# A change to a kernel

A Trainium2 kernel in raw Bass. Each change is traced through the code before it is run; then its result is given, and at the end why.

## The inputs

From the reference program:

~~~python
D_MODEL = 1024
BATCH = 1
SEQ = 512
DEPTH = 2
N_MIXERS = 2
N_A = (DEPTH + 1) // 2
N_B = DEPTH // 2
A_HEADS = 16
A_KV_HEADS = 4
A_GROUP = A_HEADS // A_KV_HEADS
A_HEAD_DIM = 64
A_QKV = A_HEADS * A_HEAD_DIM + 2 * A_KV_HEADS * A_HEAD_DIM
WINDOW = 128
BLK = 128
B_HEADS = 16
Q_LORA = 384
KV_LORA = 256
NOPE_DIM = 64
ROPE_DIM = 32
V_DIM = 64
B_IN = Q_LORA + KV_LORA + ROPE_DIM
ROPE_THETA = 10000.0
D_FF = int(math.ceil(8 * D_MODEL / 3 / 256) * 256)
EPS = 1e-6
NEG = -1e30
kernel_name = "hybrid_swa_sink_alibi_mla_swiglu_encoder"
_drawn_inputs = setup_inputs
def setup_inputs(seed: int = 0) -> dict:
    key = jax.random.key(seed)
    ks = jax.random.split(key, 20)
    def w(k, shape, fan_in):
        return jax.random.normal(k, shape, jnp.float32) * (fan_in ** -0.5)
    def gain(k, shape):
        return 1.0 + 0.02 * jax.random.normal(k, shape, jnp.float32)
    x = jax.random.normal(ks[0], (BATCH, SEQ, D_MODEL), jnp.float32)
    offset = jax.random.randint(ks[1], (BATCH, 1), 0, 1024, dtype=jnp.int32)
    positions = offset + jnp.arange(SEQ, dtype=jnp.int32)[None, :]
    return {
        "x": x,
        "positions": positions,
        "norm_mix": gain(ks[2], (DEPTH, D_MODEL)),
        "norm_ffn": gain(ks[3], (DEPTH, D_MODEL)),
        "a_w_qkv": w(ks[4], (N_A, D_MODEL, A_QKV), D_MODEL),
        "a_sink": 0.5 * jax.random.normal(ks[5], (N_A, A_HEADS), jnp.float32),
        "a_w_o": w(ks[6], (N_A, A_HEADS * A_HEAD_DIM, D_MODEL), A_HEADS * A_HEAD_DIM),
        "b_w_in": w(ks[7], (N_B, D_MODEL, B_IN), D_MODEL),
        "b_g_q": gain(ks[8], (N_B, Q_LORA)),
        "b_g_kv": gain(ks[9], (N_B, KV_LORA)),
        "b_w_uq": w(ks[10], (N_B, Q_LORA, B_HEADS * (NOPE_DIM + ROPE_DIM)), Q_LORA),
        "b_w_ukv": w(ks[11], (N_B, KV_LORA, B_HEADS * (NOPE_DIM + V_DIM)), KV_LORA),
        "b_w_o": w(ks[12], (N_B, B_HEADS * V_DIM, D_MODEL), B_HEADS * V_DIM),
        "ffn_w_gu": w(ks[13], (DEPTH, D_MODEL, 2 * D_FF), D_MODEL),
        "ffn_w_down": w(ks[14], (DEPTH, D_FF, D_MODEL), D_FF),
        "final_norm": gain(ks[15], (D_MODEL,)),
    }
def setup_inputs(seed=0):
    import zlib
    import numpy as np
    out = dict(_drawn_inputs(seed))
    spreads = {}
    factors = {'norm_mix': 5.948,
     'norm_ffn': 2.866,
     'a_sink': 5.193,
     'b_g_q': 8.0,
     'b_g_kv': 8.0,
     'final_norm': 2.86}
    for name, (base, spread) in spreads.items():
        noise = np.random.default_rng([zlib.crc32(name.encode()), seed]).standard_normal(out[name].shape)
        drawn = base * np.exp(spread * noise) if base else spread * noise
        out[name] = __import__('jax').numpy.asarray(drawn.astype(out[name].dtype))
    for name, factor in factors.items():
        out[name] = (out[name] * factor).astype(out[name].dtype)
    return out
~~~

## The kernel

This version passes the check below. Parts that the changes do not touch are left out, as marked.

~~~python
from contextlib import ExitStack
import numpy as np
import concourse.bass as bass
from concourse import mybir
F32 = mybir.dt.float32
F32R = mybir.dt.float32r
I32 = mybir.dt.int32
ALU = mybir.AluOpType
ACT = mybir.ActivationFunctionType
AX_X = mybir.AxisListType.X
P = 128
D = 1024
KD = D // P
T = 512
# ... lines 15 to 18 left out
HD = 64
WINDOW = 128
QL, KVL, ROPE, NOPE = 384, 256, 32, 64
B_IN = QL + KVL + ROPE
QK = NOPE + ROPE
DFF = 2816
FB = DFF // P
HALF = FB // 2
EPS = 1e-6
MASKED = -1e36
SLOT = HALF * P
# ... lines 30 to 38 left out
W_COLS = KD * P
# ... lines 40 to 42 left out
W_UKV = KVL // P * HG * 2 * HD
U_K, U_WOA = 0, 2
U_FFN0 = U_WOA + KD
U_B = U_FFN0 + C_FFN
U_WOB = U_B + 4 * GROUPS
U_FFN1 = U_WOB + KD
# ... lines 49 to 64 left out
B_PROJ_K = [[4, 6], [12, 13], [20, 21], [28, 29]]
B_PROJ_V = [[5, 7], [15, 17], [23, 25], [30, 31]]
# ... lines 67 to 78 left out
FFN_UNITS = FB - 2
UNITS_0 = HALF - 2
HK, HT = KD // 2, T // 2
QUART = HK * P
RAW_LAYER = FFN_UNITS + 2 * KD
def unit_of(layer, j):
    return FFN_UNITS * layer + j - 2
def raw_unit(layer, j):
    return RAW_LAYER * layer + (j - 2 if j < HALF else j - 2 + KD)
# ... lines 88 to 96 left out
def landed(c2):
    return 16 * (c2 + 1 - (KD if 2 * c2 >= C_LAT else 0))
# ... lines 99 to 106 left out
def build(nc, x, positions, norm_mix, norm_ffn, a_w_qkv, a_sink, a_w_o, b_w_in, b_g_q, b_g_kv,
          b_w_uq, b_w_ukv, b_w_o, ffn_w_gu, ffn_w_down, final_norm, out):
    ctx = ExitStack()
    with ctx:
# ... lines 111 to 119 left out
        def region(start, specs):
            tiles, at = [], start
            for name, shape, dtype in specs:
                t, at = tile_at(name, shape, dtype, at)
                tiles.append(t)
            return tiles
# ... lines 126 to 132 left out
        scratch = place["at"]
        place["at"] += scratch_size
        w_raw = [tile(f"w_raw{s}", [P, SLOT]) for s in range(2)]
# ... lines 136 to 139 left out
        rs_t = tile("rs_t", [P, T])
# ... lines 141 to 155 left out
        w_start = scratch + scratch_size
# ... lines 157 to 182 left out
        f_hi, f_lo, gate_up, gate_s, t_lo, raw_0, m1_u3 = region(ot_start, [
            ("f_hi", [P, HALF, T], F32R), ("f_lo", [P, HALF, T], F32R),
            ("gate_up", [P, 2, T], F32), ("gate_s", [P, T], F32),
            ("t_lo", [P, 4, HK, HT], F32R), ("raw_0", [P, 4 * QUART], F32), ("m1_u3", [P, T], F32)])
        gate_t, hid = gate_up[:, 0, :], gate_up[:, 1, :]
        (u2_m5,) = region(scratch + 46208, [("u2_m5", [P, T], F32)])
        t_hi, raw_1, s12 = region(scratch + 63488, [
# ... lines 190 to 197 stand in the diff
            ("h_fin", [P, 2, T], F32), ("g_fin", [P, KD, P], F32)])
        (out_n,) = region(x_start, [("out_n", [P, NT, D], F32)])
        bq_hi, bq_lo, bk_hi, bk_lo = region(x_start, [
            ("bq_hi", [P, HG, T], F32R), ("bq_lo", [P, HG, T], F32R),
            ("bk_hi", [P, HG, T], F32R), ("bk_lo", [P, HG, T], F32R)])
        cq_hi, cq_lo, ckv_hi, ckv_lo, q_n, bv, o_tmp, o_sum, s_b, bpt_hi, bpt_lo, rope_a = region(scratch, [
# ... lines 204 to 213 left out
        banks = [ctx.enter_context(nc.psum_tensor(f"bank{i}", [P, T], F32)) for i in range(8)]
        lat_banks = [banks[b] for b in (0, 1, 2, 0, 1, 2, 2, 5)]
        first_q_banks = [banks[b] for b in (3, 6, 7, 1)]
        def sem(name):
            return ctx.enter_context(nc.semaphore(name))
# ... lines 219 to 240 left out
        w_in = [sem(f"w_in{i}") for i in range(2)]
        w_hi_ready = sem("w_hi_ready")
        w_ready = sem("w_ready")
        w_used = sem("w_used")
# ... lines 245 to 252 left out
        proj_free = sem("proj_free")
# ... lines 254 to 298 left out
        krope_turned = sem("krope_turned")
        krope_copied = sem("krope_copied")
        krope_hi = sem("krope_hi")
# ... lines 302 to 308 stand in the diff
        raw_in = [sem(f"raw_in{i}") for i in range(2)]
        xg_ready = sem("xg_ready")
        t13_ready = sem("t13_ready")
        t2_ready = sem("t2_ready")
        t4_ready = sem("t4_ready")
        t_hi_ready = sem("t_hi_ready")
        t_ready = sem("t_ready")
# ... lines 316 to 324 stand in the diff
        m_read = sem("m_read")
        c_ready = sem("c_ready")
        gate_ready = sem("gate_ready")
        hid_ready = sem("hid_ready")
# ... lines 329 to 336 left out
        def f(ap):
            return ap.bitcast(F32)
# ... lines 339 to 346 left out
        g3_hi, g3_lo = (t[:, 0:HK, HT:T].rearrange("p k (w n) -> p k w n", w=2) for t in (x_hi, x_lo))
        G_HI = (w_hi[0][:, 0:2 * QUART], g1_hi[:], w_hi[1][:, 0:QUART], g3_hi)
# ... lines 349 to 357 stand in the diff
                self.block_sem, self.block_base = block_sem, block_base
                self.sq, self.ss = tiles
                self.sums, self.o_index = sums, o_index
        K_ORDER = [6, 7, 4, 5, 0, 1, 2, 3]
        LAST = KD - 1
        T_HALVES = (slice(0, T // 2), slice(T // 2, T))
        OUT_HALVES = (slice(0, D // 2), slice(D // 2, D))
        LAST_BANKS, LAST_TURNS = (7, 6), (4, 2)
# ... lines 366 to 381 left out
        norms = [
# ... lines 383 to 390 left out
        gu_v = [ffn_w_gu[i].rearrange("(k p) (j n) -> p k j n", p=P, n=P) for i in range(2)]
# ... lines 392 to 397 left out
        def _(sp):
            def load(c2, s, src, cols):
                if not (isinstance(c2, int) and c2 == 0):
                    wait(sp, w_ready, 2 * c2 + s - 1)
                dst = w_raw[s][:, 0:src.shape[1] * cols].rearrange("p (k n) -> p k n", n=cols)
# ... lines 403 to 421 left out
            with nc.allow_non_contiguous_dma(reason="gains by partition"):
                sp.dma_start(g_q[:], b_g_q[0].rearrange("(k p) -> p k", p=P)).then_inc(small_in, 16)
                sp.dma_start(g_kv[:], b_g_kv[0].rearrange("(k p) -> p k", p=P)).then_inc(small_in, 16)
            for m in range(2):
                for src, dst, made, count in ((ks_hi, kx_hi, kp_hi_ready, GROUPS), (ks_lo, kx_lo, ks_ready, 1)):
                    sp.wait_ge(made, count * (m + 1))
                    for half in range(2):
                        there, here = slice((1 - half) * HD, (2 - half) * HD), slice(half * HD, (half + 1) * HD)
                        sp.dma_start(f(dst[there, m, :]), f(src[here, m, :])).then_inc(kx_in[m], 16)
# ... lines 431 to 437 left out
            def load_raw(layer, c0, r, cols, *parts):
                if r >= 2:
                    past = r - 2
                    at = past % RAW_LAYER
# ... lines 442 to 448 stand in the diff
                for i, src in enumerate(parts):
                    dst = raw_slot[r % 2][:, i * cols:(i + 1) * cols].rearrange("p (k n) -> p k n", n=P)
                    sp.dma_start(dst, src).then_inc(raw_in[r % 2], 16)
# ... lines 452 to 465 stand in the diff
                load(c0 // 2 + 1, 0, gu_v[layer][:, :, 1, :], P)
                load(c0 // 2 + 1, 1, gu_v[layer][:, :, FB + 1, :], P)
# ... lines 468 to 476 stand in the diff
            load_wo(0, C_WOA)
            sp.wait_ge(w_used, C_WOA + 1)
            with nc.allow_non_contiguous_dma(reason="positions by partition"):
                sp.dma_start(pos_r[:], positions[0].rearrange("(t p) -> p t", p=P)).then_inc(pos_in, 16)
# ... lines 481 to 487 left out
            sp.wait_ge(w_used, C_WOB + 1)
# ... lines 489 to 492 left out
            for t in range(2):
                sp.wait_ge(out_ready[t], 1)
                sp.dma_start(ov[:, t, :], out_n[:, t, :]).then_inc(out_sent, 16)
            for piece, cols in enumerate(OUT_HALVES):
                for t in (2, 3):
                    sp.wait_ge(out_ready[t % 2], 2 + piece)
                    sp.dma_start(ov[:, t, cols], out_n[:, t, cols]).then_inc(out_sent, 16)
            sp.wait_ge(out_sent, 16 * (2 + 4))
        @block.gpsimd
        def _(pool):
            def w_split_hi(c2, s, cols, kv=False):
                wait(pool, w_in[s], landed(c2))
                if not (isinstance(c2, int) and c2 == 0):
                    wait(pool, w_used, 2 * c2 + s - 1)
                pool.tensor_scalar(split_part(w_hi, s, cols, kv), raw_part(s, cols, kv), 1.0, 1.0, ALU.mult, ALU.mult) \
                    .then_inc(w_hi_ready, 1)
# ... lines 509 to 598 left out
            for b in range(A_BLOCKS):
# ... lines 600 to 648 left out
                if b == 0:
                    w_split_hi(C_Q // 2, 1, W_COLS)
            a_o_split(A_BLOCKS - 3)
            third_hi(C_WOA)
            a_o_split(A_BLOCKS - 2)
# ... lines 654 to 662 stand in the diff
                for m in range(KD):
# ... lines 664 to 671 stand in the diff
                pool.wait_ge(raw_in[r % 2], raw_landed(r))
                if m < 2:
                    pool.wait_ge(m_done, 7 * last + (2, 6)[m])
                pool.wait_ge(w_used, b - 1)
                pool.tensor_scalar(w_hi[m % 2][:, 0:cols], raw_slot[r % 2][:, 0:cols], 1.0, 1.0, ALU.mult, ALU.mult) \
                    .then_inc(w_hi_ready, 1)
# ... lines 678 to 721 stand in the diff
                    elif half and layer == 0:
                        w_split_hi(C_LAT // 2, m % 2, W_LAT)
                    if m == 3 and mid is not None:
                        mid()
                    if n is None:
# ... lines 727 to 729 left out
                    else:
                        first = T_HALVES[0]
                        pool.wait_ge(sq_ready, n.base + LAST + 1)
                        pool.wait_ge(ss_ready, n.base + LAST)
                        pool.tensor_tensor(n.ss[:, first], n.ss[:, first], n.sq[:, 1, first], ALU.add).then_inc(ss_ready, 1)
# ... lines 735 to 869 left out
        def _(act):
# ... lines 871 to 927 left out
            def a_v_hi(t):
# ... lines 929 to 932 left out
                bank = banks[6 - t % 2][:, t // 2 * GROUPS * HD:(t // 2 + 1) * GROUPS * HD]
                act.activation(av[:, t, :, 0:HD], bank.rearrange("p (g d) -> p g d", g=GROUPS), ACT.Copy,
                               scale=rs_n[:, 2 * t:2 * t + 1]).then_inc(v_hi_ready, 1)
# ... lines 936 to 1030 left out
            def scaled(n, p):
                q = 4 * (n.number // 2) + p
                if q:
                    act.wait_ge(t4_ready, q)
                act.activation(m1_u3[:], h[:, p, :], ACT.Copy, scale=gains[:, n.gain, p, :])
# ... lines 1036 to 1049 stand in the diff
                act.wait_ge(raw_in[r % 2], raw_landed(r))
# ... lines 1051 to 1060 stand in the diff
                if g == 0:
                    act.wait_ge(raw_in[r % 2], raw_landed(r))
# ... lines 1063 to 1076 stand in the diff
                    act.wait_ge(m_done, 7 * (u - 1) + (2, 4, 6, 7)[g])
                act.activation(G_HI[g], group_raw(u, r, g), ACT.Copy).then_inc(g_hi_ready, 1)
            def take_product(layer, j, which):
                u = unit_of(layer, j)
                if which == 0 and u:
                    act.wait_ge(c_ready, 3 * u)
                act.wait_ge(m_done, 7 * u + (1, 3, 5, 7)[which])
                dst = (m1_u3[:, 0:HT], u2_m5[:, HT:T], u2_m5[:, 0:HT], m1_u3[:, HT:T])[which]
                act.activation(dst, banks[3 * (u % 2) + (0, 1, 0, 0)[which]][:, 0:HT], ACT.Copy).then_inc(m_read, 1)
            def silu(layer, j):
                if j < 2:
# ... lines 1088 to 1131 stand in the diff
                if n is not None:
                    for m in range(KD if n.gain is not None else KD - 2):
                        split_x(n, m, m % 2, h_fin[:, m % 2, :] if n.gain is None else None)
            wo_phase(norms[1])
            ffn_half(0, 0, None)
            act.wait_ge(tab_v, TAB_STEPS)
            act.activation(half_sin[:], ang[:], ACT.Sin, scale=0.5).then_inc(tab_a, 1)
            act.activation(sin_n[:, :, 16:32], ang[:], ACT.Sin).then_inc(tab_a, 1)
            ffn_half(0, 1, norms[2])
            def lat_copy(t):
                if t < NT - 1:
                    act.wait_ge(lat_done, t + 1)
                else:
                    act.wait_ge(w_used, C_LAT + 4)
                act.activation(lat[:, t, 0:QL], banks[2 * t][:, 0:QL], ACT.Copy).then_inc(lat_q_ready, 1)
# ... lines 1147 to 1152 left out
            def b_pt_hi(unit, src, dst, scale):
                wait(act, pt_done, unit + 1)
                act.activation(dst, src, ACT.Copy, scale=scale).then_inc(pt_hi_ready, 1)
# ... lines 1156 to 1175 left out
            def b_q_out(g, t):
# ... lines 1177 to 1181 left out
                act.activation(q_n[:, t, :], src[:, 0:HG * QK], ACT.Copy,
                               scale=q_scale[:, t:t + 1]).then_inc(q_out_ready, 1)
# ... lines 1184 to 1375 left out
        def _(pe):
# ... lines 1377 to 1382 left out
            def w_block(s, cols, k):
                return w_hi[s][:, k * cols:(k + 1) * cols], w_lo[s][:, k * cols:(k + 1) * cols]
# ... lines 1385 to 1590 left out
            def a_q_step(m, k):
# ... lines 1592 to 1599 left out
                if m == 2:
                    wh, wl = spare_hi[:, k * P:(k + 1) * P], spare_lo[:, k * P:(k + 1) * P]
# ... lines 1602 to 1604 left out
            def a_wo_step(m, k):
# ... lines 1606 to 1612 left out
                wh, wl = w_block(m, P, k)
# ... lines 1614 to 1684 left out
            def wo_phase(c0, u0, o_count, early):
                def third(ks):
                    for k in ks:
                        wh, wl = (w[:, k * P:(k + 1) * P] for w in third_block[c0])
                        last = product(banks[0][:], wh, wl, ot_hi[:, k, :], ot_lo[:, k, :], k == 0, k == KD - 1)
                    return last
                pe.wait_ge(w_ready, c0 + 3)
# ... lines 1692 to 1698 left out
                for s in range(2):
                    for k in ks:
                        wh, wl = w_block(s, P, k)
# ... lines 1702 to 1704 left out
                for s in range(2):
                    for k in ks:
                        last = pe.matmul(banks[6 + s][:], w_block(s, P, k)[0], ot_lo[:, k, :], start=False, stop=k == KD - 1)
                    last.then_inc(w_used, 1)
                third(range(early, KD)).then_inc(w_used, 1)
# ... lines 1710 to 1712 left out
                        project(c0 // 2 + i, s, s, u0 + 2 * i, ot_hi, ot_lo)
            def seven(layer, j):
# ... lines 1715 to 1721 stand in the diff
                    xh, xl = xs
                    for k in range(HK):
                        if g == 3:
                            wh, wl = (t[:, k, at, :] for t in (g3_hi, g3_lo))
                        else:
                            wh, wl = (t[g][:, (at * HK + k) * P:(at * HK + k + 1) * P] for t in (G_HI, G_LO))
# ... lines 1728 to 1737 left out
                pe.wait_ge(g_ready, 4 * u + 1)
                one(main[:, 0:HT], 0, 0, xs(0, early))
                one(apart[:, 0:HT], 0, 1, xs(HK, early))
                if j == 2:
                    pe.wait_ge(t_ready, 4 * layer + HK)
                pe.wait_ge(g_ready, 4 * u + 2)
                one(side[:, 0:HT], 1, 0, ts(0))
                one(apart[:, HT:T], 1, 1, ts(3))
                pe.wait_ge(g_ready, 4 * u + 3)
                pe.wait_ge(m_read, 4 * u + 1)
                one(main[:, 0:HT], 3, 1, ts(1), start=False)
                pe.wait_ge(g_ready, 4 * u + 4)
# ... lines 1750 to 1757 left out
            def ffn_half(layer, half, n, fin=None):
                c0, u0 = (C_FFN0, C_FFN1)[layer], (U_FFN0, U_FFN1)[layer]
                if n is not None:
                    def part(c, bank, blocks):
                        if blocks[0] == 0:
                            pe.wait_ge(w_ready, c0 + c + 1)
# ... lines 1764 to 1770 stand in the diff
                    part(0, 0, range(KD - 1))
                    part(1, 1, range(KD - 3))
                    part(0, 0, [KD - 1]).then_inc(w_used, 1)
                    sum_partitions(n)
                    part(1, 1, [KD - 3, KD - 2, KD - 1]).then_inc(w_used, 1)
                    part(2, 6, range(KD // 2))
                    spread(n)
                    part(2, 6, range(KD // 2, KD)).then_inc(w_used, 1)
                    part(3, 7, range(KD)).then_inc(w_used, 1)
                for j in range(HALF * half if half else 2, HALF * (half + 1)):
# ... lines 1781 to 1786 stand in the diff
                    s = m % 2
                    pe.wait_ge(proj_free, U_DOWN1 + m + 1)
                    pe.wait_ge(pt_free, T_FIN + m - 1)
                    for t in range(NT):
                        last = pe.transpose(banks[3 + s][:, t * P:(t + 1) * P], h_fin[:, s, t * P:(t + 1) * P], ident[:])
# ... lines 1792 to 1798 left out
            def last_pair(b, turn):
                def block_half(half, ks):
                    for k in ks:
                        wh, wl = w_block(1, P, k)
# ... lines 1803 to 1805 left out
                def sums(dst, tile, ts):
                    for i, t in enumerate(ts):
                        last = pe.matmul(dst[:, 2 * i:2 * i + 2], tile[:, t * P:(t + 1) * P], ones[:],
                                         start=True, stop=True)
                    last.then_inc(st_done, 1)
# ... lines 1811 to 1848 left out
            for c in range(4):
                pe.wait_ge(w_ready, C_LAT + c + 1)
                for t in range(NT):
# ... lines 1852 to 1856 left out
                    for kk in range(2):
# ... lines 1858 to 1860 left out
                        wh, wl = w_block(c % 2, B_IN, kk)
# ... lines 1862 to 1878 left out
            def b_q(g, t, mark=False):
# ... lines 1880 to 1882 left out
                bank = proj_bank(u) if g else first_q_banks[t]
                for k in range(QL // P):
                    if g == 0 and t % 2 == 0:
                        pe.wait_ge(pt_free, T_BPRE + 3 * (t // 2) + k + 1)
                    wh, wl = w_block(0, HG * QK, k)
# ... lines 1888 to 1890 left out
            def b_k(g, i, mark=False):
# ... lines 1892 to 1894 left out
                bank = proj_bank(B_PROJ_K[g][i])
                for k in range(KVL // P):
                    wh, wl = (w[1][:, k * HG * HD + i * P:k * HG * HD + (i + 1) * P] for w in (w_hi, w_lo))
# ... lines 1898 to 2201 left out
        def _(dve):
            def w_split_lo(c2, s, cols, kv=False):
                wait(dve, w_hi_ready, 2 * c2 + s + 1)
                dve.tensor_tensor(split_part(w_lo, s, cols, kv), raw_part(s, cols, kv), f(split_part(w_hi, s, cols, kv)),
                                  ALU.subtract) \
                    .then_inc(w_ready, 1)
# ... lines 2208 to 2437 left out
            dve.wait_ge(w_ready, C_WOA + 2)
# ... lines 2439 to 2442 left out
            dve.wait_ge(w_hi_ready, C_WOA + 3)
            hi, lo = third_block[C_WOA]
            dve.tensor_tensor(lo, w_raw[0][:, 0:W_COLS], f(hi), ALU.subtract).then_inc(w_ready, 1)
# ... lines 2446 to 2451 left out
            def add_to_h(bank_s, m, used, dst=None):
                wait(dve, w_used, used)
# ... lines 2454 to 2462 stand in the diff
                dve.tensor_tensor(t[:, 3, :], u2_m5[:, 0:HT], t[:, 1, :], ALU.add).then_inc(t4_ready, 1)
# ... lines 2464 to 2482 stand in the diff
                dve.tensor_tensor(w_lo[m % 2][:, 0:cols], raw_slot[r % 2][:, 0:cols], f(w_hi[m % 2][:, 0:cols]),
                                  ALU.subtract).then_inc(w_ready, 1)
            def group_lo(layer, j, g):
                u, r = unit_of(layer, j), raw_unit(layer, j)
                dve.wait_ge(g_hi_ready, 4 * u + GROUPS_DONE[g])
                dve.tensor_tensor(G_LO[g], group_raw(u, r, g), f(G_HI[g]), ALU.subtract).then_inc(g_ready, 1)
            def late_gate(layer, j):
                u = unit_of(layer, j)
                dve.wait_ge(m_done, 7 * u + 6)
                dve.wait_ge(m_read, 4 * u + 3)
                dve.wait_ge(silu_ready, FB * layer + j)
                dve.tensor_tensor(gate_t[:, HT:T], u2_m5[:, 0:HT], banks[3 * (u % 2) + 1][:, 0:HT], ALU.add) \
                    .then_inc(c_ready, 1)
            def rest_of_unit(layer, j):
                u = unit_of(layer, j)
                dve.wait_ge(m_read, 4 * u + 4)
                dve.wait_ge(f_ready, FB * layer + j)
                dve.tensor_tensor(hid[:, HT:T], m1_u3[:, HT:T], u2_m5[:, HT:T], ALU.add).then_inc(c_ready, 1)
                dve.tensor_tensor(gate_up[:, :, 0:HT], m1_u3[:].rearrange("p (c n) -> p c n", c=2),
                                  banks[3 * (u % 2) + 2][:].rearrange("p (c n) -> p c n", c=2), ALU.add) \
                    .then_inc(c_ready, 1)
# ... lines 2504 to 2520 stand in the diff
                def gate(j, bank):
                    dve.wait_ge(w_used, c0 + 2 * j + 1)
                    if layer or j:
                        dve.wait_ge(silu_ready, FB * layer + j)
# ... lines 2525 to 2565 stand in the diff
                    dve.tensor_tensor(out_n_v[:, :, m, :], banks[3 + m % 2][:].rearrange("p (t n) -> p t n", t=NT),
                                      g_fin[:, m, :].unsqueeze(1).to_broadcast([P, NT, P]), ALU.mult) \
                        .then_inc(pt_free, 1)
                final = n is not None and n.gain is None
                for m in range(KD - 2 if final else KD):
                    b = down_block(c0, half, m)
# ... lines 2572 to 2578 stand in the diff
                        w_split_lo(C_LAT // 2, m % 2, W_LAT)
                    if final:
                        if m:
                            turned(m - 1)
                    elif n is not None:
# ... lines 2584 to 2588 left out
            def last_pair(b, turned):
                def turned_half(half):
                    dve.wait_ge(pt_done, T_FIN + KD + half)
                    dve.tensor_tensor(out_n_v[:, 2 * half:2 * half + 2, LAST, :],
                                      banks[LAST_TURNS[half]][:, 0:T // 2].rearrange("p (t n) -> p t n", t=2),
                                      g_fin[:, LAST, :].unsqueeze(1).to_broadcast([P, 2, P]), ALU.mult) \
# ... lines 2595 to 2602 stand in the diff
                    if half == 0:
                        dve.tensor_scalar(ms_n[:, 0, c], late_sums[half], 1.0 / D, EPS, ALU.mult, ALU.add) \
                            .then_inc(ms_ready, 1)
                    else:
                        dve.scalar_tensor_tensor(ms_n[:, 0, c], late_sums[half], 1.0 / D, ms_n[:, 2, c],
                                                 ALU.mult, ALU.add).then_inc(ms_ready, 1)
# ... lines 2609 to 2618 left out
                    for piece in ((slice(0, D),), OUT_HALVES)[half]:
                        dve.tensor_scalar(out_n[:, t, piece], out_n[:, t, piece], rs_n[:, 2 * t:2 * t + 1], None,
# ... lines 2621 to 2627 stand in the diff
                add_half(0)
                dve.wait_ge(st_done, 4)
                dve.wait_ge(rs_n_ready, 4)
                dve.tensor_scalar(ms_n[:, 2, 4:8], norms[4].sums[:, 4:8], 1.0 / D, EPS, ALU.mult, ALU.add) \
# ... lines 2632 to 2967 left out
~~~

## The check

Each version is built for the chip and then run in the instruction-level simulator with its race detector on. The run must end, and the outputs must be finite and agree with the reference within bounds. A version can fail by a data race, a semaphore race, a deadlock, NaN or inf, wrong values, a read of memory that it has not written, or a refusal by the build. The simulator fills memory that was never written with NaN and refuses most reads of bytes that still belong to an earlier tile.

## Change 1, to the kernel above

~~~diff
--- before.py
+++ after.py
@@ -190,8 +190,9 @@
             ("t_hi", [P, 4, HK, HT], F32R), ("raw_1", [P, 4 * QUART], F32), ("s12", [P, 2 * QUART], F32)])
         (s43,) = region(scratch + 48 * 1024, [("s43", [P, 2 * QUART], F32)])
         s_pair = (s43, s12)
-        g1_hi, g1_lo, s_last = region(w_start, [
-            ("g1_hi", [P, 2 * QUART], F32R), ("g1_lo", [P, 2 * QUART], F32R), ("s_last", [P, QUART], F32)])
+        g1_hi, g1_lo = region(w_start, [("g1_hi", [P, 2 * QUART], F32R), ("g1_lo", [P, 2 * QUART], F32R)])
+        (s_last,) = region(scratch + 54 * 1024, [("s_last", [P, 2 * QUART], F32)])
+        t_sums = [t[:].rearrange("p (i n) -> p i n", i=4) for t in (s12, s_last)]
         raw_slot = (raw_0, raw_1)
         sq1, ss1, h_fin, g_fin = region(scratch + 48 * 1024, [
             ("sq1", [P, 2, T], F32), ("ss1", [P, T], F32),
@@ -302,7 +303,6 @@
         krope_ready = sem("krope_ready")
         krope_pool = sem("krope_pool")
         silu_ready = sem("silu_ready")
-        silu_rs_ready = sem("silu_rs_ready")
         f_hi_ready = sem("f_hi_ready")
         f_ready = sem("f_ready")
         early_ready = sem("early_ready")
@@ -316,9 +316,9 @@
         minus_ready = sem("minus_ready")
         s1_in = sem("s1_in")
         s3_in = sem("s3_in")
-        s2_in = sem("s2_in")
-        seed_in = sem("seed_in")
-        s4_in = sem("s4_in")
+        s2_ready = sem("s2_ready")
+        s4_ready = sem("s4_ready")
+        scaled_ready = sem("scaled_ready")
         g_hi_ready = sem("g_hi_ready")
         g_ready = sem("g_ready")
         m_done = sem("m_done")
@@ -349,9 +349,19 @@
         G_LO = (w_lo[0][:, 0:2 * QUART], g1_lo[:], w_lo[1][:, 0:QUART], g3_lo)
         def group_raw(u, r, g):
             raw = raw_slot[r % 2]
-            return (raw[:, 0:2 * QUART], raw[:, 2 * QUART:4 * QUART], s_last[:],
+            return (raw[:, 0:2 * QUART], raw[:, 2 * QUART:4 * QUART], s_last[:, u % 2 * QUART:(u % 2 + 1) * QUART],
                     s_pair[u % 2][:].rearrange("p (w k n) -> p k w n", w=2, k=HK))[g]
         GROUPS_DONE = (1, 2, 4, 3)
+        early_hi, early_lo = ([t[:, 9 - 2 * s:11 - 2 * s, :].rearrange("p k n -> p (k n)") for s in range(2)]
+                              for t in (f_hi, f_lo))
+        def silu_to(layer, j):
+            if j < 2:
+                return gate_s[:]
+            return banks[6] if j not in (HALF - 1, FB - 1) else banks[3 * ((unit_of(layer, j) + 1) % 2)]
+        def hidden_to(layer, j):
+            if j < 2:
+                return hid
+            return banks[7] if j not in (HALF - 1, FB - 1) else banks[3 * ((unit_of(layer, j) + 1) % 2) + 1]
         class Norm:
             def __init__(self, number, gain, block_sem, block_base, tiles, sums, o_index):
                 self.number, self.gain, self.base = number, gain, KD * number
@@ -442,7 +452,7 @@
                     if raw_is_unit(past):
                         j = at + 2 if at < UNITS_0 else at + 2 - KD
                         sp.wait_ge(g_ready, 4 * unit_of(past // RAW_LAYER, j) + 2)
-                        sp.wait_ge(s3_in, 16 * (unit_of(past // RAW_LAYER, j) + 1))
+                        sp.wait_ge(s4_ready, unit_of(past // RAW_LAYER, j) + 1)
                     else:
                         half, m = (0, at - UNITS_0) if at < UNITS_0 + KD else (1, at - FFN_UNITS - KD)
                         sp.wait_ge(w_ready, down_block((C_FFN0, C_FFN1)[past // RAW_LAYER], half, m) + 1)
@@ -452,14 +462,6 @@
             def load_ffn(layer, c0):
                 def unit(j):
                     load_raw(layer, c0, raw_unit(layer, j), W_COLS, gu_v[layer][:, :, j, :], gu_v[layer][:, :, FB + j, :])
-                def seed(j):
-                    u = unit_of(layer, j)
-                    if j == 2:
-                        sp.wait_ge(w_ready, c0 + 4)
-                    if u:
-                        sp.wait_ge(g_ready, 4 * u)
-                    dst = s_last[:].rearrange("p (k n) -> p k n", n=P)
-                    sp.dma_start(dst, gu_v[layer][:, HK:KD, j, :]).then_inc(seed_in, 16)
                 load(c0 // 2, 0, gu_v[layer][:, :, 0, :], P)
                 load(c0 // 2, 1, gu_v[layer][:, :, FB, :], P)
                 unit(2)
@@ -468,9 +470,6 @@
                 for half in range(2):
                     for j in range(3 if half == 0 else HALF, HALF * (half + 1)):
                         unit(j)
-                        if half == 0 or j > HALF:
-                            seed(j - 1)
-                    seed(HALF * (half + 1) - 1)
                     for m in range(KD):
                         load_raw(layer, c0, raw_down(layer, half, m), W_DOWN,
                                  down_v[layer][:, half * HALF:(half + 1) * HALF, m, :])
@@ -654,9 +653,9 @@
             def t_first(n, p):
                 layer = n.number // 2
                 pool.wait_ge(xg_ready, 4 * layer + p + 1)
-                if p or layer:
-                    pool.wait_ge(t_ready, 4 * layer + p)
-                t = s12[:].rearrange("p (i n) -> p i n", i=4)
+                if p > 1:
+                    pool.wait_ge(t_ready, 4 * layer + p - 1)
+                t = t_sums[p % 2]
                 pool.tensor_tensor(t[:, 0, :], m1_u3[:, HT:T], m1_u3[:, 0:HT], ALU.subtract).then_inc(t13_ready, 1)
                 pool.tensor_tensor(t[:, 2, :], u2_m5[:, HT:T], m1_u3[:, HT:T], ALU.subtract).then_inc(t13_ready, 1)
             def wo_phase(n, c0):
@@ -664,8 +663,8 @@
                     if m:
                         w_split_hi((c0 + m + 2) // 2, m % 2, W_COLS)
                     sum_squares(n, m, m % 2, first=m == 0)
-                    if m >= 5:
-                        t_first(n, m - 5)
+                    if m >= 6:
+                        t_first(n, m - 6)
             def down_hi(layer, c0, half, m):
                 b, r, cols = down_block(c0, half, m), raw_down(layer, half, m), W_DOWN
                 last = unit_of(layer, HALF * (half + 1) - 1)
@@ -678,44 +677,47 @@
             def sums(layer, j):
                 u, r = unit_of(layer, j), raw_unit(layer, j)
                 a11, a21, a22 = (raw_slot[r % 2][:, i * QUART:(i + 1) * QUART] for i in (0, 2, 3))
-                s3, s2 = (s_pair[u % 2][:, i * QUART:(i + 1) * QUART] for i in range(2))
                 pool.wait_ge(minus_ready, u + 1)
+                pool.dma_start(s_pair[u % 2][:, 0:QUART], a11, accum_op=ALU.add).then_inc(s3_in, 16)
                 pool.dma_start(a21, a22, accum_op=ALU.add).then_inc(s1_in, 16)
-                pool.dma_start(s3, a11, accum_op=ALU.add).then_inc(s3_in, 16)
             def more_sums(layer, j):
-                u = unit_of(layer, j)
+                u, r = unit_of(layer, j), raw_unit(layer, j)
+                a12, a22 = (raw_slot[r % 2][:, i * QUART:(i + 1) * QUART] for i in (1, 3))
                 s3, s2 = (s_pair[u % 2][:, i * QUART:(i + 1) * QUART] for i in range(2))
                 pool.wait_ge(s3_in, 16 * (u + 1))
-                pool.dma_start(s2, s3, accum_op=ALU.add).then_inc(s2_in, 16)
-                pool.wait_ge(s2_in, 16 * (u + 1))
-                pool.wait_ge(seed_in, 16 * (u + 1))
-                pool.dma_start(s_last[:], s2, accum_op=ALU.add).then_inc(s4_in, 16)
-            def scale_gate(layer, j):
-                pool.wait_ge(silu_ready, FB * layer + j + 1)
-                pool.tensor_tensor(gate_s[:], gate_s[:], rs_t[:], ALU.mult).then_inc(silu_rs_ready, 1)
+                pool.tensor_tensor(s2, s3, a22, ALU.subtract).then_inc(s2_ready, 1)
+                pool.wait_ge(s2_ready, u + 1)
+                if j == 2:
+                    pool.wait_ge(t_ready, 4 * layer + HK)
+                elif u > 1:
+                    pool.wait_ge(g_ready, 4 * (u - 2) + 4)
+                pool.tensor_tensor(s_last[:, u % 2 * QUART:(u % 2 + 1) * QUART], a12, s2, ALU.add).then_inc(s4_ready, 1)
+            def early_split_hi(c0, s):
+                pool.wait_ge(w_in[s], landed(c0 // 2 + 1))
+                pool.wait_ge(w_used, c0)
+                pool.tensor_scalar(early_hi[s], w_raw[s][:, 0:W_COLS], 1.0, 1.0, ALU.mult, ALU.mult).then_inc(w_hi_ready, 1)
             def ffn_half(layer, half, n, mid=None):
                 c0 = (C_FFN0, C_FFN1)[layer]
                 j0, j1 = HALF * half, HALF * (half + 1)
                 if half == 0:
-                    w_split_hi(c0 // 2 + 1, 0, W_COLS)
-                    w_split_hi(c0 // 2 + 1, 1, W_COLS)
+                    early_split_hi(c0, 0)
+                    early_split_hi(c0, 1)
+                    t_first(norms[2 * layer + 1], 2)
+                    sums(layer, 2)
                     t_first(norms[2 * layer + 1], 3)
-                    sums(layer, 2)
-                    scale_gate(layer, 0)
                     more_sums(layer, 2)
+                    sums(layer, 3)
                 else:
                     sums(layer, j0)
                     more_sums(layer, j0)
+                    sums(layer, j0 + 1)
                 for j in range(j0 if half else 2, j1):
-                    if j > j0:
-                        scale_gate(layer, j - 1)
                     if j + 1 < j1:
-                        sums(layer, j + 1)
                         more_sums(layer, j + 1)
-                    else:
-                        down_hi(layer, c0, half, 0)
-                        down_hi(layer, c0, half, 1)
-                scale_gate(layer, j1 - 1)
+                    if j + 2 < j1:
+                        sums(layer, j + 2)
+                down_hi(layer, c0, half, 0)
+                down_hi(layer, c0, half, 1)
                 for m in range(KD):
                     if m + 2 < KD:
                         down_hi(layer, c0, half, m + 2)
@@ -1036,14 +1038,14 @@
                 act.activation(u2_m5[:], h[:, HK + p, :], ACT.Copy, scale=gains[:, n.gain, HK + p, :]).then_inc(xg_ready, 1)
             def t_high(n, p):
                 act.wait_ge(t4_ready, 4 * (n.number // 2) + p + 1)
-                act.activation(t_hi[:, :, p, :], s12[:].rearrange("p (i n) -> p i n", i=4), ACT.Copy).then_inc(t_hi_ready, 1)
+                act.activation(t_hi[:, :, p, :], t_sums[p % 2], ACT.Copy).then_inc(t_hi_ready, 1)
             def wo_phase(n):
                 for m in range(KD):
                     split_x(n, m, m % 2)
-                    if m >= 5:
-                        t_high(n, m - 5)
-                    if m >= 4:
-                        scaled(n, m - 4)
+                    if m == 5:
+                        scaled(n, 0)
+                t_high(n, 0)
+                scaled(n, 1)
                 rms(n)
             def minus(layer, j):
                 u, r = unit_of(layer, j), raw_unit(layer, j)
@@ -1051,10 +1053,10 @@
                 if j == 2:
                     act.wait_ge(ss_ready, norms[2 * layer + 1].base + KD)
                 elif j == 3:
-                    act.wait_ge(t_ready, 4 * layer + HK)
+                    act.wait_ge(t_ready, 4 * layer + HK - 1)
                 else:
                     act.wait_ge(g_ready, 4 * (u - 2) + 3)
-                act.activation(s_pair[u % 2][:], raw_slot[r % 2][:, 2 * QUART:4 * QUART], ACT.Copy, scale=-1.0) \
+                act.activation(s_pair[u % 2][:, 0:QUART], raw_slot[r % 2][:, 2 * QUART:3 * QUART], ACT.Copy, scale=-1.0) \
                     .then_inc(minus_ready, 1)
             def group_hi(layer, j, g):
                 c0, u, r = (C_FFN0, C_FFN1)[layer], unit_of(layer, j), raw_unit(layer, j)
@@ -1063,14 +1065,14 @@
                 elif g == 1:
                     act.wait_ge(s1_in, 16 * (u + 1))
                 elif g == 2:
-                    act.wait_ge(s4_in, 16 * (u + 1))
-                else:
-                    act.wait_ge(s2_in, 16 * (u + 1))
+                    act.wait_ge(s4_ready, u + 1)
+                else:
+                    act.wait_ge(s2_ready, u + 1)
                 if j == 2:
                     if g == 1:
                         act.wait_ge(w_ready, c0 + 4)
                     else:
-                        act.wait_ge(w_used, c0 + (3 if g == 0 else 4))
+                        act.wait_ge(w_used, c0 + (1, 0, 2, 4)[g])
                 elif j == HALF and g in (0, 2):
                     act.wait_ge(w_used, c0 + 4 + KD - (1 if g == 0 else 0))
                 else:
@@ -1088,44 +1090,52 @@
                     act.wait_ge(proj_free, (U_FFN0, U_FFN1)[layer] + 1 + 2 * j)
                 else:
                     act.wait_ge(gate_ready, unit_of(layer, j) + 1)
-                act.activation(gate_s[:], gate_t, ACT.Silu).then_inc(silu_ready, 1)
+                act.activation(silu_to(layer, j)[:], gate_t, ACT.Silu).then_inc(silu_ready, 1)
             def f_high(layer, j):
                 if j < 2:
                     act.wait_ge(proj_free, (U_FFN0, U_FFN1)[layer] + 2 + 2 * j)
                 else:
                     act.wait_ge(hid_ready, unit_of(layer, j) + 1)
-                act.activation(f_hi[:, j % HALF, :], hid, ACT.Copy).then_inc(f_hi_ready, 1)
+                act.activation(f_hi[:, j % HALF, :], hidden_to(layer, j)[:], ACT.Copy).then_inc(f_hi_ready, 1)
             def ffn_half(layer, half, n):
                 j0, j1 = HALF * half, HALF * (half + 1)
                 if half == 0:
+                    first = norms[2 * layer + 1]
+                    t_high(first, 1)
+                    scaled(first, 2)
                     minus(layer, 2)
-                    t_high(norms[2 * layer + 1], 3)
+                    t_high(first, 2)
+                    scaled(first, 3)
+                    group_hi(layer, 2, 0)
+                    t_high(first, 3)
+                    minus(layer, 3)
                     silu(layer, 0)
                     f_high(layer, 0)
-                    group_hi(layer, 2, 0)
                     silu(layer, 1)
                     group_hi(layer, 2, 1)
                 else:
                     minus(layer, j0)
+                    minus(layer, j0 + 1)
                     group_hi(layer, j0, 0)
                     group_hi(layer, j0, 1)
                 for j in range(j0 if half else 2, j1):
                     if j > 2 and j > j0:
                         take_product(layer, j - 1, 3)
                     group_hi(layer, j, 3)
-                    group_hi(layer, j, 2)
                     take_product(layer, j, 0)
                     if j > 2 and j > j0:
                         silu(layer, j - 1)
+                    group_hi(layer, j, 2)
                     if j + 1 < j1:
-                        minus(layer, j + 1)
                         group_hi(layer, j + 1, 0)
+                    take_product(layer, j, 1)
                     if j > j0:
                         f_high(layer, j - 1)
-                    take_product(layer, j, 1)
-                    take_product(layer, j, 2)
                     if j + 1 < j1:
                         group_hi(layer, j + 1, 1)
+                    take_product(layer, j, 2)
+                    if j + 2 < j1:
+                        minus(layer, j + 2)
                 take_product(layer, j1 - 1, 3)
                 silu(layer, j1 - 1)
                 f_high(layer, j1 - 1)
@@ -1715,7 +1725,7 @@
                 u, c0 = unit_of(layer, j), (C_FFN0, C_FFN1)[layer]
                 main, side, apart = (banks[3 * (u % 2) + i] for i in range(3))
                 if j == 2:
-                    pe.wait_ge(proj_free, (U_FFN0, U_FFN1)[layer] + 3)
+                    pe.wait_ge(proj_free, (U_FFN0, U_FFN1)[layer] + 2)
                 if u >= 2:
                     pe.wait_ge(c_ready, 3 * (u - 1))
                 def one(o, g, at, xs, start=True):
@@ -1764,7 +1774,10 @@
                             pe.wait_ge(proj_free, u0 if bank >= 6 else u0 - 1)
                         for k in blocks:
                             pe.wait_ge(x_ready, n.base + k + 1)
-                            wh, wl = w_block(c % 2, P, k)
+                            if c < 2:
+                                wh, wl = w_block(c, P, k)
+                            else:
+                                wh, wl = (t[c - 2][:, k * P:(k + 1) * P] for t in (early_hi, early_lo))
                             last = product(banks[bank][:], wh, wl, x_hi[:, k, :], x_lo[:, k, :],
                                            k == 0, k == KD - 1)
                         return last
@@ -1781,6 +1794,8 @@
                     seven(layer, j)
                 def down(m):
                     b, f0 = down_block(c0, half, m), FB * layer + HALF * half
+                    if m == 0:
+                        pe.wait_ge(f_ready, f0 + HALF - 1)
                     project(b // 2, m % 2, m % 2, u0 + 4 + KD * half + m - m % 2, f_hi, f_lo, blocks=HALF,
                             ready=(lambda k: (f_ready, f0 + k + 1)) if m == 0 else None)
                 def turn(m):
@@ -2454,9 +2469,21 @@
                 dst = h[:, m, :] if dst is None else dst
                 bank = banks[6 + bank_s] if bank_s is not None else banks[0]
                 dve.tensor_tensor(dst, h[:, m, :], bank[:], ALU.add).then_inc(proj_free, 1)
+            down_tmp = (gate_s[:], gate_t)
+            downs = [0]
+            def scaled_down(m, cols, bank):
+                downs[0] += 1
+                tmp = down_tmp[m % 2][:, cols]
+                dve.tensor_tensor(tmp, bank, rs_t[:, cols], ALU.mult).then_inc(scaled_ready, 1)
+                dve.wait_ge(scaled_ready, downs[0])
+                return tmp
+            def add_down(m, used, dst=None):
+                dve.wait_ge(w_used, used)
+                tmp = scaled_down(m, slice(0, T), banks[6 + m % 2][:])
+                dve.tensor_tensor(h[:, m, :] if dst is None else dst, h[:, m, :], tmp, ALU.add).then_inc(proj_free, 1)
             def t_last(n, p):
                 q = 4 * (n.number // 2) + p
-                t = s12[:].rearrange("p (i n) -> p i n", i=4)
+                t = t_sums[p % 2]
                 dve.wait_ge(t13_ready, 2 * q + 2)
                 dve.tensor_tensor(t[:, 1, :], t[:, 0, :], u2_m5[:, HT:T], ALU.subtract).then_inc(t2_ready, 1)
                 dve.wait_ge(t2_ready, q + 1)
@@ -2464,19 +2491,20 @@
             def t_low(n, p):
                 q = 4 * (n.number // 2) + p
                 dve.wait_ge(t_hi_ready, q + 1)
-                dve.tensor_tensor(t_lo[:, :, p, :], s12[:].rearrange("p (i n) -> p i n", i=4), f(t_hi[:, :, p, :]),
-                                  ALU.subtract).then_inc(t_ready, 1)
+                dve.tensor_tensor(t_lo[:, :, p, :], t_sums[p % 2], f(t_hi[:, :, p, :]), ALU.subtract).then_inc(t_ready, 1)
             def wo_phase(n, c0):
                 for m in range(KD):
                     add_to_h(None if m == 2 else m % 2, m, c0 + m + 1)
                     if m:
                         w_split_lo((c0 + m + 2) // 2, m % 2, W_COLS)
-                    if m >= 6:
-                        t_low(n, m - 6)
                     split_x_lo(n, m)
-                    if m >= 5:
-                        t_last(n, m - 5)
-                t_low(n, 2)
+                    if m == 6:
+                        t_last(n, 0)
+                t_low(n, 0)
+                t_last(n, 1)
+            def early_split_lo(c0, s):
+                dve.wait_ge(w_hi_ready, c0 + s + 3)
+                dve.tensor_tensor(early_lo[s], w_raw[s][:, 0:W_COLS], f(early_hi[s]), ALU.subtract).then_inc(w_ready, 1)
             def down_lo(layer, c0, half, m):
                 b, r, cols = down_block(c0, half, m), raw_down(layer, half, m), W_DOWN
                 dve.wait_ge(w_hi_ready, b + 1)
@@ -2504,17 +2532,17 @@
                 dve.wait_ge(c_ready, 3 * u + 3)
                 dve.tensor_tensor(gate_t, gate_t, rs_t[:], ALU.mult).then_inc(gate_ready, 1)
             def hidden(layer, j):
-                dve.wait_ge(silu_rs_ready, FB * layer + j + 1)
+                dve.wait_ge(silu_ready, FB * layer + j + 1)
+                if layer or j:
+                    dve.wait_ge(f_ready, FB * layer + j)
                 if j < 2:
                     dve.wait_ge(w_used, (C_FFN0, C_FFN1)[layer] + 2 * j + 2)
-                    if layer or j:
-                        dve.wait_ge(f_ready, FB * layer + j)
                     dve.tensor_tensor(hid, banks[(1, 7)[j]][:], gate_s[:], ALU.mult).then_inc(proj_free, 1)
                 else:
-                    dve.tensor_tensor(hid, hid, gate_s[:], ALU.mult).then_inc(hid_ready, 1)
+                    dve.tensor_tensor(hidden_to(layer, j)[:], hid, silu_to(layer, j)[:], ALU.mult).then_inc(hid_ready, 1)
             def f_low(layer, j):
                 dve.wait_ge(f_hi_ready, FB * layer + j + 1)
-                dve.tensor_tensor(f_lo[:, j % HALF, :], hid, f(f_hi[:, j % HALF, :]), ALU.subtract).then_inc(f_ready, 1)
+                dve.tensor_tensor(f_lo[:, j % HALF, :], hidden_to(layer, j)[:], f(f_hi[:, j % HALF, :]), ALU.subtract).then_inc(f_ready, 1)
             def ffn_half(layer, half, n, mid=None):
                 c0 = (C_FFN0, C_FFN1)[layer]
                 j0, j1 = HALF * half, HALF * (half + 1)
@@ -2525,41 +2553,40 @@
                     dve.tensor_tensor(gate_t, banks[bank][:], rs_t[:], ALU.mult).then_inc(proj_free, 1)
                 if half == 0:
                     first = norms[2 * layer + 1]
-                    w_split_lo(c0 // 2 + 1, 0, W_COLS)
+                    early_split_lo(c0, 0)
                     invert_n(first)
-                    w_split_lo(c0 // 2 + 1, 1, W_COLS)
+                    early_split_lo(c0, 1)
+                    t_low(first, 1)
+                    t_last(first, 2)
+                    t_low(first, 2)
                     t_last(first, 3)
+                    group_lo(layer, 2, 0)
+                    t_low(first, 3)
                     take_rs_t(first)
                     gate(0, 0)
-                    t_low(first, 3)
                     hidden(layer, 0)
                     f_low(layer, 0)
                     gate(1, 6)
-                    group_lo(layer, 2, 0)
                     group_lo(layer, 2, 1)
-                else:
-                    group_lo(layer, j0, 0)
-                    group_lo(layer, j0, 1)
                 for j in range(j0 if half else 2, j1):
                     if j > 2 and j > j0:
                         rest_of_unit(layer, j - 1)
                     group_lo(layer, j, 3)
-                    group_lo(layer, j, 2)
                     if j > j0:
                         hidden(layer, j - 1)
+                    group_lo(layer, j, 2)
                     if j + 1 < j1:
                         group_lo(layer, j + 1, 0)
                     else:
                         down_lo(layer, c0, half, 0)
                     if j > j0:
                         f_low(layer, j - 1)
-                    late_gate(layer, j)
                     if j + 1 < j1:
                         group_lo(layer, j + 1, 1)
-                    else:
-                        down_lo(layer, c0, half, 1)
+                    late_gate(layer, j)
                 rest_of_unit(layer, j1 - 1)
                 hidden(layer, j1 - 1)
+                down_lo(layer, c0, half, 1)
                 f_low(layer, j1 - 1)
                 def turned(m):
                     dve.wait_ge(pt_done, T_FIN + m + 1)
@@ -2572,7 +2599,10 @@
                     if final and m >= 2:
                         dve.wait_ge(pt_done, T_FIN + m - 1)
                         dve.wait_ge(sq_ready, n.base + m - 1)
-                    add_to_h(m % 2, m, b + 1, h_fin[:, m % 2, :] if final else None)
+                    if half == 0 and m == LAST:
+                        group_lo(layer, HALF, 0)
+                        group_lo(layer, HALF, 1)
+                    add_down(m, b + 1, h_fin[:, m % 2, :] if final else None)
                     if m + 2 < KD:
                         down_lo(layer, c0, half, m + 2)
                     elif half and layer == 0:
@@ -2595,8 +2625,9 @@
                         .then_inc(pt_free, 1)
                 def add_half(half):
                     dve.wait_ge(w_used, b + 1 + half)
-                    dve.tensor_tensor(h_fin[:, 1, T_HALVES[half]], h[:, LAST, T_HALVES[half]],
-                                      banks[LAST_BANKS[half]][:, 0:T // 2], ALU.add).then_inc(proj_free, 1)
+                    tmp = scaled_down(half, T_HALVES[half], banks[LAST_BANKS[half]][:, 0:T // 2])
+                    dve.tensor_tensor(h_fin[:, 1, T_HALVES[half]], h[:, LAST, T_HALVES[half]], tmp, ALU.add) \
+                        .then_inc(proj_free, 1)
                 def finish(half):
                     c = slice(4 * half, 4 * half + 4)
                     dve.wait_ge(st_done, 5 + half)
@@ -2621,7 +2652,7 @@
                                           ALU.mult).then_inc(out_ready[0], 1)
                 dve.wait_ge(pt_done, T_FIN + LAST - 2)
                 dve.wait_ge(sq_ready, norms[4].base + LAST - 2)
-                add_to_h(0, LAST - 1, b, h_fin[:, 0, :])
+                add_down(LAST - 1, b, h_fin[:, 0, :])
                 turned(LAST - 2)
                 turned(LAST - 1)
                 dve.wait_ge(sq_ready, norms[4].base + LAST - 1)
~~~

### Trace

1. Hunks in order.
 - Regions: `s_last` moves to scratch+54K and doubles to 2*QUART; `t_sums` is (s12, s_last).
 - Semaphores: `silu_rs_ready`, `s2_in`, `seed_in`, `s4_in` go; `s2_ready`, `s4_ready`, `scaled_ready` come.
 - `group_raw` takes a half of `s_last`; `early_hi/lo` are views of f_hi/f_lo blocks 7..10; `silu_to`/`hidden_to` name PSUM banks 6/7, or 3/4 and 0/1 for the last unit of a half.
 - SP: slot reuse waits on `s4_ready`; the seed loads go.
 - Pool: `t_first` is moved and double buffered; `sums` issues the s3 DMA, then s1; `more_sums` uses two tensor_tensor; `scale_gate` goes; `sums(j+2)` runs ahead.
 - Act: `minus` covers one quarter and runs two units ahead; group waits and order change.
 - PE: the j=2 wait is U+2; parts 2 and 3 read early_*; `down(0)` waits on f_ready.
 - DVE: rs_t is applied after the down product; the order changes.

2. Space and overlap. QUART = 512 fp32 = 2048 B, so `s_last` is 55296..59392 from scratch. s43 ends at 53248, `ss1` at 55296, and `t_hi` starts at 63488. `h_fin` shares 54K..58K, but DVE writes it in the last half, after its own `group_lo(...,2)` reads. Closed for the printed tiles; the other scratch tiles are left out.

3. Arithmetic. Before: s3 = a11-a21, s2 = s3-a22, s4 = a12+s2, with a12 reloaded as the seed. Raw quarters are gate k0-3, gate k4-7, up k0-3, up k4-7, so index 1 is that same a12. `pool.tensor_tensor(s2, s3, a22, ALU.subtract)` matches. Moving rs_t from `gate_s` to after the down product is linear, as tokens lie on the free axis in both. Values hold.

4. Early blocks. f_hi blocks 7..10 are bytes 14336..22528 of the ot region, which ot may share. `pool.wait_ge(w_used, c0)` puts the write after every wo product. DVE waits on `w_hi_ready` c0+3 and c0+4; PE waits on `w_ready` c0+3 and c0+4. Parts 0 and 1 alone now use w_hi[0] and w_hi[1], so `(1, 0, 2, 4)[g]` gives c0+1 for group 0, c0+2 for group 2 and c0+4 for group 3 (x tiles). `f_high(7)` comes long after part 3. Closed.

5. PSUM. Does silu(j) overwrite bank 6 while `hidden(j-1)` reads it? Act ran `f_high(j-1)`, which waits on hid_ready, before silu(j). Bank 7: `hidden(j)` waits on f_ready for j, so both readers of the earlier value are done. Unit 10 has u=8 and uses banks 3 and 4; unit 9 left them by `rest_of_unit(9)`, and PE reaches `seven(11)` only after the downs consumed f_ready of unit 10. Down on banks 6/7 waits on `f0 + HALF - 1`, which is f_low(9). Each DVE op has one PSUM tensor input, as the Trainium skill requires. Closed.

6. Transform buffers. p=0: s12, p=1: s_last, p=2: s12 after t_ready 1, p=3: s_last after t_ready 2. `minus(3)` writes s12 after t_ready 3 (p=2 done). s4 of j=2 writes s_last after t_ready 4. For u>1, `g_ready, 4*(u-2)+4` means the same half was read by group 2. Layer 1 has u=20 and 21 with the same parities. Closed.

7. Deadlock at the start of the half. Act: t_high(0), scaled(1), rms, t_high(1), scaled(2), minus(2), t_high(2), scaled(3), group_hi(2,0), t_high(3), minus(3). DVE: t_low(0), t_last(1), early lo 0, invert, early lo 1, t_low(1), t_last(2), t_low(2), t_last(3), group_lo(2,0), t_low(3). Pool: t_first(1), early hi 0/1, t_first(2), sums(2), t_first(3), more_sums(2), sums(3). Each wait between these lists is met by an earlier entry of another list; the rms body is left out. Middle trip j=5: rest_of_unit(4), group 3, silu(4), hidden(4), group 2, group 0 of 6 also advance. No cycle is seen.

8. Group 0/1 of unit 11 on DVE at m=7: group_hi(11,0) waits on w_used c0+11, which is down(6); nothing there needs add_down(7). `minus(12)` needs raw r=18, freed by down_lo(7) at DVE m=5. Closed.

9. `scaled_down`: DVE waits on its own `scaled_ready` before the add, so the read after write is covered; the counter steps once per call.

10. DMA semaphores with the extra lookahead. s3_in: `more_sums(j)` waits 16*(u+1) before the next `sums`, so one s3 transfer is in flight. s1_in: `pool.dma_start(a21, a22, accum_op=ALU.add).then_inc(s1_in, 16)` is waited on only by Act, in `group_hi(…,1)`: `act.wait_ge(s1_in, 16 * (u + 1))`. Can two be in flight?
 - Middle trip: sums(j+2) waits on minus_ready of j+2. In Act's loop j, `minus(layer, j + 2)` follows `group_hi(layer, j + 1, 1)`, which waited for s1 of j+1. Ordered.
 - First trip, layer 0: sums(2) issues s3 and s1. Pool then does t_first(3), more_sums(2) (waiting on s3_in 16, its own s2_ready and t_ready 4) and sums(3), which waits on minus_ready 2. Act issues `minus(layer, 3)` before `silu(layer, 0)`, and group_hi(2,1) comes two functions later. minus(3) waits on raw_in and t_ready 3, neither of which depends on s1 of j=2.

11. So s1 of unit 3 may start while s1 of unit 2 is unfinished, both adding 16 to `s1_in`. Act then waits for s1_in >= 16, which a mixture of the two can meet. Does the completed s3_in of unit 2 help? It was issued before s1 on the queue, and says nothing about s1. Does queue order help? The Trainium skill's DMA page says completion is not FIFO per issuing engine, and that two DMAs in flight on one semaphore can pass a wait before the first has landed.

12. The same holds at half 1: Act does `minus(layer, j0)` and `minus(layer, j0 + 1)` before group_hi(j0,1), and Pool does sums(11), more_sums(11), sums(12). Before the change, minus(j+1) came after group_hi(j,1) had waited on s1_in, so one transfer was in flight. The new order drops that link.

13. Weighing. Arithmetic, banks, early blocks and waits close. The open fault is `s1_in`: its wait for unit 2 (value 16) can be met by increments of unit 3's transfer, with nothing ordering the first before the second. Group 1 could then be read from a half-added a21, but the ambiguity in the semaphore is met first. It is in the program order on every schedule, although a detector that treats one queue as ordered would let it by. The forecast is a semaphore race on `s1_in` at the first FFN half.

Verdict before the run: it fails with a semaphore race (chance of passing: 27 in 100).

### Result

The version failed with a semaphore race.

~~~text
SemaphoreRace: Activation (I-2190) waits for semaphore $204 s1_in >= 16, which can be met by Pool (I-889) (incremented it to 16) and also by Pool (I-901) (incremented it to 32): on hardware the wait may pass after either.
~~~

## Trying a fix

Steps 10 to 12 found this fault: I-889 is the `s1_in` transfer of unit 2, I-901 that of unit 3, and the Activation wait for 16 is `group_hi(layer, 2, 1)`. Ordering each transfer after its predecessor's full count, inside `sums`, mends both halves and both layers.

~~~diff
--- before.py
+++ after.py
@@ -680,4 +680,6 @@
                 pool.wait_ge(minus_ready, u + 1)
                 pool.dma_start(s_pair[u % 2][:, 0:QUART], a11, accum_op=ALU.add).then_inc(s3_in, 16)
+                if u:
+                    pool.wait_ge(s1_in, 16 * u)
                 pool.dma_start(a21, a22, accum_op=ALU.add).then_inc(s1_in, 16)
             def more_sums(layer, j):
~~~

The transfer of unit u now starts only after `s1_in` holds 16 * u, so its increments follow every increment that the preceding `group_hi` wait counted. The wait needs only a transfer Pool has already issued, so it closes no cycle, and no count changes. `s3_in` is already serialized by `more_sums`. The remaining risk is a fault hidden behind this one, in the moved `s_last`, the early blocks or the reordered lists, partly resting on left-out lines; passing is more likely than not. Chance of passing: 76 in 100.

The patched version passed the check.

The run confirms that `pool.wait_ge(s1_in, 16 * u)` removes the semaphore race and that no other fault shows, though the patched version was not run on a chip. The patch cures the fault. It gives up the overlap of two s1 transfers at the head of a half, for units 2 and 3 or 11 and 12, and holds Pool's later instructions there until the first has landed; in middle trips Activation already ordered them. The early `minus` and `sums` stay.

## Why change 1 failed

A wait for a count is safe against a later increment that is ordered after the wait, or after the increments that the wait counted. Here neither order held. The Trainium skill's DMA page warns of this case: of two transfers in flight on one semaphore, early increments of the later one can fill the count that a wait for the earlier one expects.

Before the change, Activation's own order gave the first: `minus(layer, j + 1)` came after `group_hi(layer, j, 1)`. The patch gives the second.

The result could be wrong on a chip: increments of both transfers could reach 16 while part of a21 is not yet summed.

The trace in hindsight. The forecast was right, by the true cause. Steps 10 and 11 decided it.

One slip, in step 10: "group_hi(2,1) comes two functions later". Three calls, `silu(layer, 0)`, `f_high(layer, 0)` and `silu(layer, 1)`, stand between `minus(layer, 3)` and it. The conclusion stands.

Step 7 rests partly on left-out lines, as it says of rms, and step 2 on scratch tiles left out. Apart from the added wait in `sums`, the patched version keeps the code of steps 2 to 9, so its pass settles those doubts for the checker. The half-1 case of step 12 was not named by the message; by the code it has the same fault, and the added wait in `sums` covers it.

To carry over. When a change issues DMAs further ahead, check for each completion semaphore whether the next transfer's increments still come after the wait for the previous one, or after the increments which that wait counted. If two can be in flight, a wait for the first one's count does not show which one landed; a wait for the full count of both does show that both landed.
